# A change to a kernel

A Trainium2 kernel in raw Bass. Each change is traced through the code before it is run; then its result is given, and at the end why.

## The inputs

From the reference program:

~~~python
D_MODEL = 1024
BATCH = 1
SEQ = 512
DEPTH = 2
GRID_W = 64
CTX_LEN = 256
D_FF = 4 * D_MODEL
N_MOD = 6
MLA_HEADS = 8
QK_NOPE = 64
QK_ROPE = 32
QK_DIM = QK_NOPE + QK_ROPE
V_DIM = 64
MLA_WIDTH = MLA_HEADS * V_DIM
Q_LORA = 256
KV_LORA = 128
AXIS_DIM = QK_ROPE // 2
ROPE_THETA = 10000.0
Q_BLOCK = 128
SM_SCALE = 1.0 / math.sqrt(QK_DIM)
CONF_WIDTH = 256
CONF_K = 31
SC_WIDTH = 256
SC_K = 3
MIX_WIDTH = MLA_WIDTH + CONF_WIDTH + SC_WIDTH
Q_END = Q_LORA
KV_START = Q_END
KV_END = KV_START + KV_LORA
ROPE_END = KV_END + QK_ROPE
CONF_END = ROPE_END + 2 * CONF_WIDTH
IN_WIDTH = CONF_END + 3 * SC_WIDTH
EPS = 1e-6
DEPTH_2 = 1
HEAD_DIM = 64
ROPE_DIMS = HEAD_DIM // 4
ROPE_THETA_2 = 500000.0
NORM_EPS = 1e-6
NEG_INF = -1e30
NSA_HEADS = 8
NSA_KV_GROUPS = 2
NSA_Q_PER_KV = NSA_HEADS // NSA_KV_GROUPS
CMP_BLOCK = 32
CMP_STRIDE = 16
CMP_HIDDEN = 256
SLC_BLOCK = 64
SLC_TOPN = 16
FORCE_SCORE = 1e3
WIN = 512
NSA_QBLOCK = 64
DIL_PATTERNS = ((128, 1), (512, 4), (2048, 16))
def setup_inputs(seed=0):
    out = dict(first_inputs(seed))
    for name, value in second_inputs(seed + 1).items():
        if name != "x":
            out[name + "_2"] = value
    return out
def setup_inputs(seed=0):
    import zlib
    import numpy as np
    out = dict(_drawn_inputs(seed))
    spreads = {}
    factors = {'g_q': 4.124,
     'conf_dw_b': 3.534,
     'conf_ln_b': 4.733,
     'norm1_g_2': 4.546,
     'nsa_q_norm_2': 8.0,
     'nsa_k_norm_2': 8.0,
     'cmp_pe_k_2': 6.522,
     'dil_q_norm_2': 8.0,
     'dil_k_norm_2': 8.0,
     'cmp_pe_v_2': 6.922,
     'norm2_g_2': 8.0}
    for name, (base, spread) in spreads.items():
        noise = np.random.default_rng([zlib.crc32(name.encode()), seed]).standard_normal(out[name].shape)
        drawn = base * np.exp(spread * noise) if base else spread * noise
        out[name] = __import__('jax').numpy.asarray(drawn.astype(out[name].dtype))
    for name, factor in factors.items():
        out[name] = (out[name] * factor).astype(out[name].dtype)
    return out
~~~

## The kernel

This version passes the check below. Parts that the changes do not touch are left out, as marked.

~~~python
from contextlib import ExitStack
import numpy as np
import concourse.bass as bass
from concourse import mybir
ALU = mybir.AluOpType
ACT = mybir.ActivationFunctionType
AX = mybir.AxisListType
F32 = mybir.dt.float32
FR = mybir.dt.float32r
U32 = mybir.dt.uint32
# ... lines 11 to 17 stand in the diff
SM = 1.0 / float(np.sqrt(np.float64(96)))
G_PRE, G_POST, G_PRE2, G_POST2, G_Q, G_KV, DW_B, LN_G, LN_B, G_BR, CW, SW, B_MOD = (
    0, 8, 16, 24, 32, 34, 35, 37, 39, 41, 49, 111, 117)
# ... lines 21 to 24 left out
NAT = [slice(128 * i, 128 * i + 128) for i in range(4)]
STRIDED = [slice(a, 512, 4) for a in range(4)]
PART_OF = {event: part for part, events in {
    "att_products": ("k_mm", "q_mm", "v_mm", "rot", "scores", "turned", "values", "pair", "turned_sums", "center"),
    "sparse_products": ("hid_mm", "hidt_mm", "kz_mm", "vcm_mm", "gate_mm", "bones", "rot2", "bs_mm", "bt_mm", "ns_mm", "nt_mm", "no_mm"),
# ... lines 30 to 36 stand in the diff
    "sparse_evicted": ("bs_exp", "ptc", "ns_exp", "ns_turned", "yn"),
    "dilated_evicted": ("mg", "ds_exp", "ds_turned", "yd"),
    "route_evicted": ("qp", "keys", "g_exp", "chosen", "g"),
    "mix_evicted": ("z_act", "m_hi", "y", "relu", "act_hi", "down0"),
    "peer_evicted": ("gelu", "w_hi", "pd0"),
# ... lines 42 to 48 stand in the diff
    "head_rows": ("rope_scaled", "rope_sin", "rope_cos", "rope_add", "blocks"),
    "sparse_rows": ("bs_masked", "bs_max", "bs_less", "bs_sum", "bs_recip", "bs_gate", "bs_gated", "bs_ready",
                    "ns_max", "ns_negmax", "ns_recip", "ns_gate", "ns_ready"),
# ... lines 52 to 63 left out
class Engine:
    def __init__(self, k, e):
        self.k, self.e, self.seen, self.recent, self.split_to = k, e, {}, None, -1
    def wait_ge(self, name, key):
        if self.k.counting:
            return
        part = PART_OF.get(name, name)
        s = self.k.signals[part]
        value = s.at[name, key]
        if self.seen.get(part, 0) < value:
            self.seen[part] = value
            self.e.wait_ge(s.sem, value)
    def done(self, name, key, step=1):
        part = PART_OF.get(name, name)
        s = self.k.signals.get(part)
        if s is None:
            s = self.k.signals[part] = Signal(self.k.nc.alloc_semaphore(f"s_{part}"), step)
        s.value += step
        assert self.k.counting or s.at[name, key] == s.value, (name, key)
        s.at[name, key] = s.value
        if step == 1:
            self.recent = (name, key)
        return s.sem, step
# ... lines 87 to 94 left out
class Ring:
# ... lines 96 to 100 left out
    def take(self, eng, key, *ends):
        i, before = self.free.pop(0)
        for end in before:
            eng.wait_ge(*end)
        self.at[key] = self.bufs[i]
        if ends:
            self.free.append((i, ends))
        else:
            self.held[key] = i
        return self.bufs[i]
    def give(self, key, *ends):
        self.free.append((self.held.pop(key), ends))
    def of(self, key):
        return self.at.get(key, self.bufs[0])
class Linear:
    def __init__(self, name, nslab, K, ncol, segs, hh, hl, ready, ends, side=1, order=None):
        self.name, self.nslab, self.K, self.ncol, self.hh, self.hl = name, nslab, K, ncol, hh, hl
        self.segs = segs if callable(segs) else lambda c: segs
# ... lines 119 to 130 left out
def span(segs):
    return min(s for s, _ in segs), max(s + n for s, n in segs)
# ... lines 133 to 145 left out
    k.X = new("X", [128, 8, 768])
    k.Y = new("Y", [128, 8, 768])
# ... lines 148 to 152 left out
    k.td = [new(f"TD{i}", [128, 768]) for i in range(2)]
    k.rs = [new(f"RS{i}", [128, 768]) for i in range(2)]
    k.epsc = new("epsc", [128, 1])
    k.ident = new("ident", [128, 128])
    k.ones = new("ones", [128, 128])
# ... lines 158 to 164 left out
    k.mrow = [new(f"mrow{i}", [128, 256]) for i in range(2)]
    k.csil = new("csil", [128, 48])
    k.AB = new("AB", [128, 6, 8, 2])
# ... lines 168 to 194 left out
    k.ACC = new("ACC", [128, UW - 32])
# ... lines 196 to 333 left out
def which(s0):
    return 0 if s0 < 512 else 1
def landed_slab(n):
    return f"slab{n % 2}", n
def sync_send(k, sp, n):
    if n >= len(k.plan):
        return
    name, i, split, src = k.plan[n]
# ... lines 342 to 346 left out
    sp.e.dma_start(k.stage[n % 2][:, 0:src.shape[-1]], src).then_inc(*sp.landed(f"slab{n % 2}", n))
# ... lines 348 to 373 left out
def tensor_mod(k, pe, l, s):
    if s < 24:
# ... lines 376 to 380 left out
        for kk in range(8):
            q = 32 * (kk % 4)
            mm = pe.e.matmul(p[q:q + 32, 0:256], k.csil[:, 2 * kk:2 * kk + 32], w[:, kk, :], start=(kk < 4), stop=(kk >= 4),
                             tile_position=(0, q))
# ... lines 385 to 391 left out
        mm = pe.e.transpose(p[:, 512 + 128 * j:640 + 128 * j], k.mrow[s % 2][:, 128 * j:128 * j + 128], k.ident[:, :])
    mm.then_inc(*pe.done("mod_col", (l, s)))
    k.psum.give(("mod", l, s), ("mod_set", (l, s)))
def scalar_mod(k, act, l, s):
# ... lines 396 to 402 left out
    act.e.activation(k.mrow[s % 2][:, :], p[:, 0:256], ACT.Copy).then_inc(*act.done("mod_row", (l, s)))
# ... lines 404 to 408 left out
def vector_mod_close(k, dve, l, s):
# ... lines 410 to 412 left out
    dve.e.tensor_reduce(m, p[:, 512:768].rearrange("p (c g r) -> p c r g", c=2, g=4)[:, :, 0:2, :], AX.X,
                        ALU.add).then_inc(*dve.done("mod_sum", (l, s)))
    dve.wait_ge("mod_sum", (l, s))
    dve.e.tensor_tensor(
        m, m, k.cols[l][:, o:o + 2].rearrange("p (c v) -> p c v", v=1).broadcast_to([128, 2, 2]),
        ALU.add).then_inc(*dve.done("mod_set", (l, s)))
def vector_scales(k, dve, l, dst, m, g, plus):
    dve.wait_ge("mod_set", (l, 4 * m + 3))
    for v in range(2):
        dve.e.scalar_tensor_tensor(k.AB[:, dst, :, v], k.MODs[l][:, 8 * m:8 * m + 8, v], plus, k.cols[l][:, g:g + 8],
                                   ALU.add, ALU.mult).then_inc(*dve.done("scale", (l, dst, v)))
# ... lines 424 to 430 stand in the diff
        mods = [m for s in begun for m in k.mods[L.name, s]] + (mods if not begun else [])
        out = {c: ring.take(pe, (L.name, c), *L.ends(c)) for c in g}
        each = len(g) > 1 and (L.K == 8 or len(g) == 4)
        parts = [L.order] if len(g) == 1 else [[kk] for kk in L.order] if each else [L.order[:-1], L.order[-1:]]
        for part in parts:
            if len(g) == 2 and len(part) == 1 and part[0] == L.order[L.K // 2]:
                while mods:
                    tensor_mod(k, pe, *mods.pop(0)[1:])
            for c in g:
# ... lines 440 to 443 left out
                cs = slice(128 * (c % L.per), 128 * (c % L.per) + 128)
                for kk in part:
                    first, last = kk == L.order[0], kk == L.order[-1]
                    pe.wait_ge(*L.ready(kk))
                    for (s0, sn) in L.segs(c):
                        o, z = out[c][:, s0:s0 + sn], slice(s0, s0 + sn)
# ... lines 450 to 484 left out
def scalar_square(k, act, name, c, src, a, b, squares=None):
    t = (squares or k.TA).take(act, (name, c), ("stat", (name, c)))
    act.e.activation(t[:, a:b], src[:, a:b], ACT.Square).then_inc(*act.done("square", (name, c)))
def scalar_square_summed(k, act, name, c, src, a, b):
    t = k.TA.take(act, (name, c), ("sq_sum", (name, c + 1)) if c < 7 else ("stat", (name, 7)))
    act.e.activation(t[:, a:b], src[:, a:b], ACT.Square).then_inc(*act.done("square", (name, c)))
def vector_square_sum(k, dve, name, c, a, b):
    t, before = k.TA.of((name, c)), k.TA.of((name, c - 1))
    dve.wait_ge("square", (name, c))
    if c > 1:
        dve.wait_ge("sq_sum", (name, c - 1))
    dve.e.tensor_tensor(t[:, a:b], t[:, a:b], before[:, a:b], ALU.add).then_inc(*dve.done("sq_sum", (name, c)))
def tensor_stat_sum(k, pe, name, segs, ring=None):
    ring = ring or k.psum
    p, t = ring.take(pe, ("stat", name), ("rstd_ln", name)), k.TA.of((name, 7))
    pe.wait_ge("sq_sum", (name, 7))
    for (s0, sn) in segs:
        mm = pe.e.matmul(p[:, s0:s0 + sn], k.ones[:, :], t[:, s0:s0 + sn], start=True, stop=True)
    mm.then_inc(*pe.done("stat", (name, 7)))
def tensor_stat(k, pe, name, c, n, segs, ring=None, squares=None, keep=False):
    ring, squares = ring or k.psum, squares or k.TA
    if c == 0:
        ring.take(pe, ("stat", name))
    p, t = ring.of(("stat", name)), squares.of((name, c))
    pe.wait_ge("square", (name, c))
    for (s0, sn) in segs:
        mm = pe.e.matmul(p[:, s0:s0 + sn], k.ones[:, :], t[:, s0:s0 + sn], start=(c == 0), stop=(c == n - 1))
    mm.then_inc(*pe.done("stat", (name, c)))
    if c == n - 1 and not keep:
        ring.give(("stat", name), ("rstd_ln", name))
# ... lines 515 to 517 left out
def scalar_rstd_log(k, act, name, n, D, segs, ring, *ends):
# ... lines 519 to 521 left out
    act.wait_ge("stat", (name, n - 1))
    act.e.activation(r[:, a:b], p[:, a:b], ACT.Ln, bias=k.epsc[:, 0:1], scale=1.0 / D).then_inc(*act.done("rstd_ln", name))
def scalar_rstd_root(k, act, name, segs):
    a, b = span(segs)
    r = k.RS.of(name)
    act.wait_ge("rstd_ln", name)
    act.e.activation(r[:, a:b], r[:, a:b], ACT.Exp, scale=-0.5).then_inc(*act.done("rstd", name))
def scalar_norm_split(k, act, name, n, segs, shift, hh, *free):
    for c in range(n):
        for (s0, sn) in segs:
            z = slice(s0, s0 + sn)
            t = k.TD.of((name, c))
            act.wait_ge("norm_t", (name, c, s0))
            for end in free:
                act.wait_ge(*end)
            if shift:
                act.e.activation(hh[:, c, z], t[:, z], ACT.Identity, bias=shift(c, s0)).then_inc(
# ... lines 539 to 541 left out
def vector_norm_split(k, dve, name, src, segs, scale, shift, hh, hl, *free):
    def low(c):
        t = k.TD.of((name, c))
        for (s0, sn) in segs:
            z = slice(s0, s0 + sn)
# ... lines 547 to 550 left out
            i = dve.e.scalar_tensor_tensor(hl[:, c, z], t[:, z], b, hh[:, c, z].bitcast(F32), ALU.add, ALU.subtract)
        i.then_inc(*dve.done("norm_lo", (name, c)))
    r = k.RS.of(name)
    for c, s in enumerate(src):
        t = k.TD.take(dve, (name, c), ("norm_lo", (name, c)))
        dve.wait_ge("rstd", name)
        for (s0, sn) in segs:
            z = slice(s0, s0 + sn)
            dve.e.scalar_tensor_tensor(t[:, z], s[:, z], scale(c, s0), r[:, z], ALU.mult, ALU.mult).then_inc(
                *dve.done("norm_t", (name, c, s0)))
        if c > 0:
            low(c - 1)
# ... lines 563 to 592 stand in the diff
    for (s0, sn) in segs:
        n, o = sn // 4, 192 * (1 - i) + s0 // 4
        for q in range(4):
# ... lines 596 to 610 stand in the diff
    t, p = k.TA.take(act, ("roots", y), ("rows_mm", x)), k.psum.of(("moments", y))
    act.wait_ge("moments", (y, 7))
# ... lines 613 to 628 stand in the diff
    t, p = k.TA.of(("roots", y)), k.psum.of(("moments", y))
    r, u = t[:, 192:192 + n], t[:, 384:384 + n]
    dve.wait_ge("root1", y)
    dve.e.reciprocal(r, t[:, 0:n]).then_inc(*dve.done("inverse1", y))
    dve.wait_ge("inverse1", y)
    dve.e.tensor_tensor(u, r, p[:, MOMENTS[1]:MOMENTS[1] + n], ALU.mult).then_inc(*dve.done("gains", (y, 0)))
    dve.wait_ge("gains", (y, 0))
    dve.e.scalar_tensor_tensor(u, p[:, MOMENTS[2]:MOMENTS[2] + n], 2.0, u, ALU.mult, ALU.add).then_inc(*dve.done("gains", (y, 1)))
# ... lines 637 to 643 stand in the diff
def vector_add_norm_split(k, dve, names, segs, gain, scale, shift, hh, hl, *free):
    y, x = names
    a, b = span(segs)
    ry, rx = k.RS.of(y), k.RS.of(x)
    def low(c):
        u = k.TD.of((x, c))
        for (s0, sn) in segs:
            z = slice(s0, s0 + sn)
# ... lines 652 to 654 left out
            i = dve.e.scalar_tensor_tensor(hl[:, c, z], u[:, z], shift(c, s0) if shift else 0.0, hh[:, c, z].bitcast(F32),
                                           ALU.add, ALU.subtract)
        i.then_inc(*dve.done("norm_lo", (x, c)))
    for c in range(8):
        t = k.TD.take(dve, (y, c), ("x_new", (y, c)))
        dve.wait_ge("rstd", y)
        for (s0, sn) in segs:
            z = slice(s0, s0 + sn)
            dve.e.scalar_tensor_tensor(t[:, z], k.Y[:, c, z], gain(c, s0), ry[:, z], ALU.mult, ALU.mult).then_inc(
                *dve.done("norm_t", (y, c, s0)))
        dve.wait_ge("norm_t", (y, c, segs[-1][0]))
        dve.e.tensor_tensor(k.X[:, c, a:b], k.X[:, c, a:b], t[:, a:b], ALU.add).then_inc(*dve.done("x_new", (y, c)))
# ... lines 667 to 669 left out
        dve.wait_ge("rstd", x)
        dve.wait_ge("x_new", (y, c))
        for (s0, sn) in segs:
            z = slice(s0, s0 + sn)
            dve.e.scalar_tensor_tensor(u[:, z], k.X[:, c, z], scale(c, s0), rx[:, z], ALU.mult, ALU.mult).then_inc(
                *dve.done("norm_t", (x, c, s0)))
    low(7)
def vector_norm_in_place(k, dve, name, src, segs, gain, key):
    a, b = span(segs)
    r = k.RS.of(name)
    dve.wait_ge("rstd", name)
# ... lines 681 to 683 left out
def sync_start(k, sp, io):
    sp.e.dma_start(k.X[:, :, 0:512], io["xT"]).then_inc(*sp.landed("x_lat"))
    sp.e.dma_start(k.X[:, :, 512:768], io["ctxT"]).then_inc(*sp.landed("x_ctx"))
def pool_start(k, pool, io):
    pool.e.dma_start(k.ident[:, :], io["ident"]).then_inc(*pool.landed("ident"))
    pool.e.dma_start(k.ones[:, :], io["ones"]).then_inc(*pool.landed("ones"))
# ... lines 690 to 696 left out
def vector_start(k, dve):
    dve.e.memset(k.epsc[:, :], EPS).then_inc(*dve.done("eps", 0))
# ... lines 699 to 703 left out
    dve.e.tensor_tensor(k.fold[:, :], k.ident[:, 0:64], k.ident[:, 64:128], ALU.add).then_inc(*dve.done("fold", 0))
    for s in range(8):
        vector_mod(k, dve, 0, s)
def scalar_start(k, act):
# ... lines 708 to 717 left out
    for c in range(8):
        scalar_square(k, act, ("x", 0), c, k.X[:, c, :], 0, 768)
def tensor_start(k, pe):
    pe.wait_ge("ident", 0)
    pe.wait_ge("ones", 0)
# ... lines 723 to 729 stand in the diff
    return lambda c, s0: k.MODs[l][:, 8 * m + c, which(s0):which(s0) + 1]
def padded(buf, c, s0, sn):
    o = 16 if s0 == 0 else 16 + 512 + 16
# ... lines 733 to 735 left out
def z_linear(k, l):
    return Linear(("w_in", l), 7, 8, 256, lambda c: [LAT, CTX] if c < 2 else both(l), k.HH, k.HL,
                  lambda kk: ("norm_lo", (("x", l), kk)), lambda c: [z_event(l, Z_KINDS[c])], 4 if l else 2)
def tensor_z(k, pe, l):
    segs = both(l)
    for c in tensor_linear(k, pe, z_linear(k, l)):
        if c == 6:
            tensor_stat(k, pe, ("kvn", l), 0, 1, [LAT, CTX], None, k.ZS)
# ... lines 744 to 749 left out
            pe.e.matmul(p[0:96, 0:512], k.rotM[:, :], k.KR[:, 0:512], start=True, stop=True).then_inc(*pe.done("rot", (l, "k")))
def scalar_z(k, act, l):
    if l == 1:
# ... lines 753 to 758 stand in the diff
    for c in scalar_linear(k, act, L):
        a, b = span(L.segs(c))
        kind, p = Z_KINDS[c], k.psum.of((L.name, c))
        if kind[0] in "ac":
            continue
        if kind[0] in "gh":
# ... lines 765 to 784 left out
        if kind == "g1":
            rows = [(("kvn", l), 128, [LAT, CTX], ("kv_normed", l)), (("qn", l), 256, both(l), ("q_normed", l))]
            for name, D, segs, end in rows:
                scalar_rstd_log(k, act, name, 1 if D == 128 else 2, D, segs, k.psum, end)
            for name, D, segs, end in rows:
                scalar_rstd_root(k, act, name, segs)
def vector_z(k, dve, l):
# ... lines 792 to 795 left out
    if l == 0:
        vector_scales(k, dve, 0, 0, 1, G_PRE, 1.0)
        dve.wait_ge("scale", (0, 0, 1))
# ... lines 799 to 804 stand in the diff
        if kind[0] not in "ac":
            continue
# ... lines 807 to 810 left out
        for (s0, sn) in L.segs(c):
            i = dve.e.tensor_tensor(padded(dst, j, s0, sn), p[:, s0:s0 + sn], g[:, s0:s0 + sn], ALU.mult)
        i.then_inc(*dve.done("z_dve", (l, kind)))
        if kind == "a1":
            col, segs = k.cols[l], both(l)
            vector_norm_in_place(k, dve, ("kvn", l), [k.ZKV[:, :]], [LAT, CTX], lambda c: col[:, G_KV + c:G_KV + c + 1],
                                 ("kv_normed", l))
            vector_norm_in_place(k, dve, ("qn", l), [k.ZQ[:, j, :] for j in range(2)], segs,
                                 lambda c: col[:, G_Q + c:G_Q + c + 1], ("q_normed", l))
# ... lines 820 to 840 left out
    scored, turned, outs, pairs, head, done = [], [], [], [], [], 0
# ... lines 842 to 895 left out
def tensor_att(k, pe, l):
    segs = both(l)
    if l == 0:
        tensor_mod_close(k, pe, 0, 21)
    for kind, u in att_order(l):
        if kind == "head":
            tensor_head(k, pe, l, *u)
        elif kind == "v":
            p = k.psum.take(pe, ("v", l, u), ("v", (l, u)))
            pe.wait_ge("kv_normed", l)
# ... lines 906 to 925 left out
        elif kind == "values":
# ... lines 927 to 932 left out
            for b in range(nb):
                for half in range(2):
                    t = nb * half + b
                    mm = pe.e.matmul(o[64 * half:64 * half + 64, q0:q0 + 128], k.V[:, k0 // 128 + t, 64 * h:64 * h + 64],
                                     ptb[:, 128 * t:128 * t + 128], start=(b == 0), stop=(b == nb - 1),
                                     tile_position=(0, 64 * half))
# ... lines 939 to 941 left out
        elif kind == "pair":
# ... lines 943 to 945 left out
            for (s0, sn) in segs:
                for half in range(2):
                    mm = pe.e.matmul(p[64 * half:64 * half + 64, s0:s0 + sn], k.fold[:, :],
                                     k.OT.of((l, 2 * u + half))[:, s0:s0 + sn], start=True, stop=True,
                                     tile_position=(0, 64 * half))
# ... lines 951 to 953 left out
            for q in range(nq):
                for half in range(2):
                    n = nq * (2 * u + half) + q
                    mm = pe.e.matmul(p[64 * half:64 * half + 64, 128 * q:128 * q + 128],
                                     k.MX[:, 1, n:n + 1].broadcast_to([128, 64]), k.ident[:, :], start=True, stop=True,
                                     tile_position=(0, 64 * half))
# ... lines 960 to 979 left out
def tensor_head(k, pe, l, h, part):
    segs = both(l)
    if part == 0:
        p = k.psum.take(pe, ("kh", l, h), ("k_head", (l, h)))
        pe.wait_ge("kv_normed", l)
        pe.wait_ge(f"wkv{l}", 0)
        for (s0, sn) in (LAT, CTX):
            mm = pe.e.matmul(p[:, s0:s0 + sn], k.WKV[:, 128 * h:128 * h + 128], k.ZKV[:, s0:s0 + sn], start=True, stop=True)
        mm.then_inc(*pe.done("k_mm", (l, h)))
    elif part == 1:
        p = k.psum.take(pe, ("qh", l, h), ("q_head", (l, h)))
        pe.wait_ge("q_normed", l)
        pe.wait_ge(f"wq{l}", 0)
        for (s0, sn) in segs:
# ... lines 994 to 1002 left out
def scalar_att(k, act, l):
    segs = both(l)
    a, b = span(segs)
    act.wait_ge(*z_linear(k, l).end)
    for kind, u in att_order(l):
# ... lines 1008 to 1010 left out
        elif kind == "head":
            h, part = u
# ... lines 1013 to 1019 left out
            elif part == 1:
                qb = k.QR.take(act, (l, h), end)
                act.wait_ge("q_mm", (l, h))
                act.e.activation(qb[:, a:b], k.psum.of(("qh", l, h))[0:96, a:b], ACT.Copy,
                                 scale=SM).then_inc(*act.done("q_head", (l, h)))
# ... lines 1025 to 1039 left out
        elif kind == "pair":
            act.wait_ge("turned_sums", (l, u))
            act.e.activation(k.Y[:, u, a:b], k.psum.of(("sums", l, u))[:, a:b], ACT.Copy).then_inc(*act.done("sum_rows", (l, u)))
# ... lines 1043 to 1059 left out
        elif u[0] == "silu":
            for j in range(2):
                act.wait_ge("conf_normed", (l, j))
                act.e.activation(k.Y[:, 4 + j, a:b], k.Y[:, 4 + j, a:b], ACT.Silu,
                                 bias=k.cols[l][:, LN_B + j:LN_B + j + 1]).then_inc(*act.done("silu", (l, j)))
    act.mark(f"att{l}")
def vector_att(k, dve, l):
    segs = both(l)
# ... lines 1068 to 1079 left out
    for kind, u in att_order(l):
# ... lines 1081 to 1098 left out
        elif u[0] == "tap":
            _, i, j, t = u
            buf, taps, w0 = ((k.U, 31, CW), (k.CH, 3, SW))[i]
            src = buf[:, j, 16 + t - taps // 2:16 + t - taps // 2 + n]
# ... lines 1103 to 1124 left out
        elif u[0] == "centered":
            dve.wait_ge("center", l)
            for j in range(2):
                dve.e.scalar_tensor_tensor(k.Y[:, 4 + j, a:b], k.psum.of(("center", l))[:, a:b], -1.0 / 256,
                                           k.Y[:, 4 + j, a:b], ALU.mult, ALU.add).then_inc(*dve.done("centered", (l, j)))
        elif u[0] == "normed":
            r = k.RS.of(("conf", l))
            dve.wait_ge("rstd", ("conf", l))
# ... lines 1133 to 1140 left out
def vector_rope(k, dve, buf, place, key):
# ... lines 1142 to 1148 left out
    dve.e.tensor_tensor(buf[:, 0:512], buf[:, 0:512], t[0:96, 0:512], ALU.add).then_inc(*dve.done("roped", key))
def pool_att(k, pool, io, l):
# ... lines 1151 to 1153 left out
    pool.wait_ge("norm_lo", (("x", l), 7))
    pool.e.dma_start(k.WQ[:, :, :], io["w_q_b"][l]).then_inc(*pool.landed(f"wq{l}"))
def o_linear(k, l):
    return Linear(("w_o", l), 4, 8, 256, both(l), k.HH, k.HL,
                  lambda kk: ("m_lo", (l, kk)) if kk >= 4 else ("norm_lo", (("att", l), kk)),
                  lambda c: [("y", (l, c))], 2, [4, 5, 6, 7, 0, 1, 2, 3])
def up_linear(k, l, g):
    return Linear(("up", l, g), 2, 8, 256, both(l), k.HH, k.HL, lambda kk: ("norm_lo", (("mlp", l), kk)),
                  lambda c: [("relu", (l, g, c))], 4 if g == 0 else 1)
def down_linear(k, l, g):
    return Linear(("down", l, g), 2, 4, 512, both(l), k.AHm, k.ALm, lambda kk: ("act_lo", (l, g, kk)),
# ... lines 1165 to 1187 stand in the diff
def scalar_mix(k, act, l):
    segs = both(l)
    a, b = span(segs)
    act.wait_end(f"att{l}", "pe", "dve", "act")
    for c in range(4, 8):
        for (s0, sn) in segs:
            z = slice(s0, s0 + sn)
            act.wait_ge("branch", (l, 6))
            act.e.activation(k.HH[:, c, z], k.Y[:, c, z], ACT.Copy).then_inc(*act.done("m_hi", (l, c, s0)))
    scalar_rstd(k, act, ("att", l), 4, 512, segs, k.psum, norm_end(("att", l), 4, segs))
    scalar_norm_split(k, act, ("att", l), 4, segs, None, k.HH)
# ... lines 1199 to 1211 stand in the diff
        U = up_linear(k, l, g)
        for c in scalar_linear(k, act, U):
            t = k.TA.take(act, (U.name, c), ("act_lo", (l, g, c)))
# ... lines 1215 to 1220 left out
        D = down_linear(k, l, g)
        for c in scalar_linear(k, act, D):
            if g == 0:
                act.wait_ge("chunk", (D.name, c))
                act.wait_ge("x_new", (("y", l), 7))
# ... lines 1226 to 1235 stand in the diff
    act.mark(f"layer{l}")
def vector_mix(k, dve, l):
# ... lines 1238 to 1260 stand in the diff
    for g in range(8):
        U = up_linear(k, l, g)
        for c in vector_linear(k, dve, U):
            t = k.TA.of((U.name, c))
# ... lines 1265 to 1271 left out
        D = down_linear(k, l, g)
        for c in vector_linear(k, dve, D):
            if g > 0:
                dve.wait_ge("chunk", (D.name, c))
                dve.wait_ge("down0" if g == 1 else "down", (l, g - 1, c))
# ... lines 1277 to 1291 stand in the diff
        vector_add_norm_split(k, dve, residual(l, 1), segs, lambda c, s0: k.last_gain[:, c:c + 1],
                              lambda c, s0: k.cols2[:, C_N1 + c:C_N1 + c + 1], None, k.HH2, k.HL2)
    dve.mark(f"layer{l}")
# ... lines 1295 to 1335 left out
def scalar_rope_raw(k, act, key, src):
    if key[0] not in ("q", "kc"):
        k.OB.take(act, key, out_end(key))
    act.e.activation(head_rows(k, key), src, ACT.Copy).then_inc(*act.done("rope_raw", key))
def scalar_rope_square(k, act, key):
# ... lines 1341 to 1343 left out
    act.e.activation(t[:, 0:n], head_rows(k, key), ACT.Square).then_inc(*act.done("rope_sq", key))
def scalar_rope_roots(k, act, keys):
    n = 31 if keys and keys[0][0] == "kc" else 512
    for key in keys:
        r, p = k.RS.take(act, key, ("rope_add", key)), k.psn.of(("bones", key))
        act.wait_ge("bones", key)
        act.e.activation(r[:, 0:n], p[:, 0:n], ACT.Ln, bias=k.epsc[:, 0:1], scale=1.0 / 64).then_inc(*act.done("rope_ln", key))
    for key in keys:
        r = k.RS.of(key)
        act.wait_ge("rope_ln", key)
        act.e.activation(r[:, 0:n], r[:, 0:n], ACT.Exp, scale=-0.5).then_inc(*act.done("rope_rstd", key))
# ... lines 1355 to 1398 left out
def pool_heads(k, pool, io):
# ... lines 1400 to 1408 left out
    pool.wait_ge("x_new", (("ymlp", 1), 7))
# ... lines 1410 to 1414 left out
    L = z2_linear(k)
# ... lines 1416 to 1433 left out
    L = z2_linear(k)
# ... lines 1435 to 1471 left out
    L = z2_linear(k)
# ... lines 1473 to 1614 left out
        L = dqk_linear(k, hp)
# ... lines 1616 to 1671 left out
    for kind, u in piece:
# ... lines 1673 to 1715 left out
    for kind, u in piece:
# ... lines 1717 to 1745 left out
def vector_nsa(k, dve, piece):
    for kind, u in piece:
        if kind == "block_scores":
# ... lines 1749 to 1759 left out
            dve.e.tensor_tensor(pcv, p[:, 0:256].rearrange("p (h c) -> p h c", h=8)[:, :, 0:31], msk,
                                ALU.add).then_inc(*dve.done("bs_masked", u))
            dve.wait_ge("bs_masked", u)
            dve.e.tensor_reduce(cst[:, 0, :], pcv, AX.X, ALU.max).then_inc(*dve.done("bs_max", u))
# ... lines 1764 to 1766 left out
            dve.e.tensor_reduce(cst[:, 1, :], pcv, AX.X, ALU.add).then_inc(*dve.done("bs_sum", u))
# ... lines 1768 to 1830 left out
def scalar_gates(k, act):
    dil = dil_order()
    L = mg_linear(k)
# ... lines 1834 to 1837 left out
    for c in scalar_linear(k, act, L):
        ob = k.OBm.take(act, c, (f"ob{c % 2}", ("mg", c)))
        act.wait_ge("chunk", (L.name, c))
        act.e.activation(ob, k.psn.of((L.name, c))[:, 0:512], ACT.Tanh, scale=0.5).then_inc(*act.done("mg", c))
# ... lines 1842 to 1884 left out
    for kind, u in piece:
# ... lines 1886 to 1910 left out
def scalar_dil(k, act, piece):
    for kind, u in piece:
        hp, a, j = u
        if kind == "scores":
            pb, m = k.DPb.of(u), k.dsms.of(u)
            act.wait_ge("ds_negmax", u)
            act.e.activation(pb[:, :], pb[:, :], ACT.Exp, bias=m[:, 3:4], accum_out=m[:, 1:2]).then_inc(
# ... lines 1918 to 1927 left out
    for kind, u in piece:
# ... lines 1929 to 1970 left out
def scalar_merge(k, act):
# ... lines 1972 to 1974 left out
    for c in (4, 5, 0, 1, 2, 3):
        act.wait_ge("yn", (3, 7))
        act.wait_ge("yd", (1, 3, 1))
        act.e.activation(k.YH[:, c, :], k.Y[:, c, 0:512], ACT.Copy).then_inc(*act.done("y_hi", c))
    for c in scalar_linear(k, act, dil_up_linear(k)):
        pass
    for c in scalar_linear(k, act, nsa_up_linear(k)):
        act.wait_ge("upm", c)
        act.e.activation(k.HH2[:, c, :], k.UP[:, c, :], ACT.Copy, scale=0.5).then_inc(*act.done("um_hi", c))
# ... lines 1984 to 1987 left out
def vector_merge(k, dve):
# ... lines 1989 to 1991 left out
    for c in (4, 5, 0, 1, 2, 3):
        dve.wait_ge("y_hi", c)
        dve.e.tensor_tensor(k.YL[:, c, :], k.Y[:, c, 0:512], k.YH[:, c, :].bitcast(F32), ALU.subtract).then_inc(
# ... lines 1995 to 2004 left out
    for c in vector_linear(k, dve, nsa_up_linear(k)):
# ... lines 2006 to 2008 left out
        dve.e.scalar_tensor_tensor(gb[:, :], gb[:, :], 1.0, k.psn.of(("up_nsa", c))[:, 0:512], ALU.add, ALU.mult).then_inc(
# ... lines 2010 to 2012 left out
        dve.e.tensor_tensor(k.UP[:, c, :], k.UP[:, c, :], gb[:, :], ALU.add).then_inc(*dve.done("upm", c))
# ... lines 2014 to 2016 left out
    for c in vector_linear(k, dve, o2_linear(k)):
        dve.wait_ge("chunk", ("w_o2", c))
        dve.e.tensor_tensor(k.X[:, c, 0:512], k.X[:, c, 0:512], k.psn.of(("w_o2", c))[:, 0:512], ALU.add).then_inc(
# ... lines 2020 to 2038 left out
    L = q_linear(k)
# ... lines 2040 to 2054 left out
    for kind, tt, i in pieces:
# ... lines 2056 to 2079 left out
    for kind, tt, i in pieces:
# ... lines 2081 to 2107 left out
def vector_top16(k, dve, src, tmp, mx, ix, key):
    dve.e.max(mx[:, 0:8], src).then_inc(*dve.done("first8", key))
    dve.wait_ge("first8", key)
    dve.e.max_index(ix[:, 0:8], mx[:, 0:8], src)
    dve.e.match_replace(tmp, mx[:, 0:8], src, -3e38).then_inc(*dve.done("rest", key))
# ... lines 2113 to 2116 left out
def vector_route(k, dve, pieces):
    for kind, tt, i in pieces:
# ... lines 2119 to 2134 left out
        elif kind == "choose" and 9 <= i <= 16:
# ... lines 2136 to 2139 left out
            dve.e.tensor_tensor(k.CAND[:, h, :, :], sa, sb, ALU.add).then_inc(*dve.done("sums", (tt, h)))
# ... lines 2141 to 2143 left out
        elif kind == "choose" and i == 17:
# ... lines 2145 to 2149 left out
            dve.e.tensor_tensor(gv, k.M2[:, :, :], k.M2[:, :, 0:1].broadcast_to([128, 8, 16]), ALU.subtract).then_inc(
# ... lines 2151 to 2157 left out
            dve.e.tensor_reduce(k.sg[:, 0, :], gv, AX.X, ALU.add).then_inc(*dve.done("g_sum", tt))
# ... lines 2159 to 2174 left out
        elif kind == "choose" and i in (19, 21):
# ... lines 2176 to 2184 left out
            dve.e.tensor_reduce(k.EE[:, c, :], k.CAND[:, :, :, :].rearrange("p h a b -> p (h a) b"), AX.X,
                                ALU.add).then_inc(*dve.done("picked", (tt, c)))
def pool_route(k, pool, io, pieces):
    for kind, tt, i in pieces:
# ... lines 2189 to 2207 left out
    for kind, tt, i in pieces:
# ... lines 2209 to 2330 left out
def scalar_late(k, act):
    for g in range(32):
# ... lines 2333 to 2340 left out
        L = p_linear(k, g)
        for c in scalar_linear(k, act, L):
            if g == 0:
                act.wait_ge("chunk", (L.name, c))
                act.e.activation(k.Y[:, c, 0:512], k.psn.of((L.name, c))[:, 0:512], ACT.Copy).then_inc(
# ... lines 2346 to 2348 left out
def vector_late(k, dve):
    for g in range(32):
# ... lines 2351 to 2354 left out
        L = p_linear(k, g)
        for c in vector_linear(k, dve, L):
            if g > 0:
                dve.wait_ge("chunk", (L.name, c))
                dve.wait_ge("pd0" if g == 1 else "pd", (g - 1, c))
                dve.e.tensor_tensor(k.Y[:, c, 0:512], k.Y[:, c, 0:512], k.psn.of((L.name, c))[:, 0:512], ALU.add).then_inc(
                    *dve.done("pd", (g, c)))
            if g == 31:
                dve.wait_ge("pd", (g, c))
                dve.e.tensor_tensor(k.X[:, c, 0:512], k.X[:, c, 0:512], k.Y[:, c, 0:512], ALU.add).then_inc(
# ... lines 2365 to 2395 left out
def sync_late(k, sp, io):
    for n in range(k.slab_of[("u", NPRE - 1), 0] + 5, len(k.plan)):
        sync_send(k, sp, n)
    for c in range(8):
# ... lines 2400 to 2402 left out
        sp.e.dma_start(io["out"][:, c, :], k.X[:, c, 0:512]).then_inc(*sp.landed(f"out{c % 4}", c))
# ... lines 2404 to 2461 left out
def rings(k):
    k.rings = []
    def ring(bufs):
        k.rings.append(Ring(bufs))
        return k.rings[-1]
    k.psum = ring(k.ps)
    k.psw, k.psn = ring(k.ps[0:2]), ring([p[:, z:z + 512] for p in k.ps[2:4] for z in (0, 512)])
    k.TA, k.TD, k.RS = ring(k.ta), ring(k.td), ring(k.rs)
# ... lines 2470 to 2484 left out
        for ring in k.rings:
# ... lines 2486 to 2502 left out
def tables():
# ... lines 2504 to 2524 left out
    cc, ss = rope2(end)
# ... lines 2526 to 2645 left out
~~~

## The check

Each version is built for the chip and then run in the instruction-level simulator with its race detector on. The run must end, and the outputs must be finite and agree with the reference within bounds. A version can fail by a data race, a semaphore race, a deadlock, NaN or inf, wrong values, a read of memory that it has not written, or a refusal by the build. The simulator fills memory that was never written with NaN and refuses most reads of bytes that still belong to an earlier tile.

## Change 1, to the kernel above

~~~diff
--- before.py
+++ after.py
@@ -11,7 +11,7 @@
 EPS = 1e-6
 NEG = -1e30
 LAT = (0, 512)
-MOMENTS = (0, 192, 512, 704)
+MOMENTS = (0, 192, 512)
 CTX = (512, 256)
 SLAB = 2048
 NPRE = 22
@@ -30,7 +30,7 @@
     "dilated_products": ("ds_mm", "dt_mm", "do_mm"),
     "route_products": ("keys_mm", "chosen_mm", "g_mm"),
     "mod_products": ("mod_mm", "mod_col"),
-    "rms_rows": ("square", "rstd_ln", "rstd", "root1", "root2"),
+    "rms_rows": ("square", "rstd_ln", "xx", "rstd", "root1", "root2"),
     "sums": ("moments", "rows_mm"),
     "att_evicted": ("k_head", "q_head", "v", "p_exp", "p_turned", "o_out", "sum_rows", "silu"),
     "heads_evicted": ("kvc", "rope_raw", "rope_sq", "rope_ln", "rope_rstd", "vsw", "gate_rows", "gate", "dv", "hid_rows", "hid", "kz", "vcm"),
@@ -42,7 +42,7 @@
     "merge_evicted": ("y_hi", "um_hi"),
     "zeros": ("eps", "csil_zeroed", "fold", "zeroed", "kv_zeroed", "pc_zeroed", "kd_zeroed"),
     "scaled": ("scale", "scale_sq", "gains", "cols_scaled", "mod_sum", "mod_set"),
-    "normed": ("norm_t", "norm_lo", "x_new", "sq_sum", "xy", "inverse1", "inverse2", "summed", "kv_normed", "q_normed", "branch"),
+    "normed": ("norm_t", "norm_lo", "x_new", "sq_sum", "xy", "inverse1", "inverse2", "summed", "xx_kept", "kv_normed", "q_normed", "branch"),
     "convolved": ("tap", "conv", "centered", "conf_normed"),
     "att_rows": ("row_max", "recip", "o_scaled", "rope_s", "rope_c", "roped", "kr_copy"),
     "mix_rows": ("z_dve", "m_lo", "relu_sq", "act_lo", "down"),
@@ -424,7 +424,7 @@
 def vector_scale_squares(k, dve, l, d):
     dve.wait_ge("scale", (l, d, 1))
     dve.e.tensor_tensor(k.AB[:, 4 + d // 2, :, :], k.AB[:, d, :, :], k.AB[:, d, :, :], ALU.mult).then_inc(
-        *dve.done("scale_sq", d + 4 * l))
+        *dve.done("scale_sq", (l, d)))
 def tensor_linear(k, pe, L, ring=None):
     ring = ring or k.psum
     for begun, g in L.groups():
@@ -563,30 +563,56 @@
     low(len(src) - 1)
 def norm_end(name, n, segs):
     return "norm_t", (name, n - 1, segs[-1][0])
-def tensor_moments(k, pe, names, d, c, segs):
-    y, x = names
-    if c == 0:
-        k.psum.take(pe, ("moments", y))
-    p = k.psum.of(("moments", y))
-    pe.wait_ge("square", (x, c))
-    pe.wait_ge("square", (y, c))
-    pe.wait_ge("xy", (y, c))
-    pe.wait_ge("scale_sq", d + 4 * y[1])
-    src = [k.TA.of((y, c))] * 2 + [k.TD.of(("xy", y, c)), k.RS.of((x, c))]
-    for m, o in enumerate(MOMENTS):
+def scalar_y_squares(k, act, y, d, c, segs):
+    a, b = span(segs)
+    act.wait_ge("scale", (y[1], d, 1))
+    over = ("sq_sum", (y, c + 1)) if c < 6 else ("moments", (y, c))
+    t = k.TA.take(act, ("yy", y, c), over)
+    act.e.activation(t[:, a:b], k.Y[:, c, a:b], ACT.Square).then_inc(*act.done("square", ("yy", y, c)))
+    if c < 7:
+        t = k.RS.take(act, ("gy", y, c), over)
         for (s0, sn) in segs:
-            v, n, o = which(s0), sn // 4, o + s0 // 4
-            if m in (1, 2):
-                w = k.AB[:, (4 + d // 2) if m == 1 else d, c, v:v + 1].broadcast_to([128, 32])
-            else:
-                w = k.ones[:, 0:32]
-            for q in range(4):
-                mm = pe.e.matmul(p[32 * q:32 * q + 32, o:o + n], w, src[m][:, s0 + n * q:s0 + n * q + n],
-                                 start=(c == 0 and m % 2 == 0 and s0 == 0),
-                                 stop=(c == 7 and m % 2 == 1 and s0 == segs[-1][0]), tile_position=(0, 32 * q))
-    mm.then_inc(*pe.done("moments", (y, c)))
-    if c == 7:
-        k.psum.give(("moments", y), ("summed", y))
+            z, v = slice(s0, s0 + sn), which(s0)
+            i = act.e.activation(t[:, z], k.Y[:, c, z], ACT.Square, scale=k.AB[:, d, c, v:v + 1])
+        i.then_inc(*act.done("square", ("gy", y, c)))
+def vector_xy(k, dve, y, d, c, segs):
+    dve.wait_ge("scale", (y[1], d, 1))
+    t = k.TD.take(dve, ("xy", y, c), ("sq_sum", (y, c + 1)) if c < 6 else ("moments", (y, c)))
+    for (s0, sn) in segs:
+        z, v = slice(s0, s0 + sn), which(s0)
+        if c < 7:
+            i = dve.e.scalar_tensor_tensor(t[:, z], k.X[:, c, z], k.AB[:, d, c, v:v + 1], k.Y[:, c, z], ALU.mult, ALU.mult)
+        else:
+            i = dve.e.tensor_tensor(t[:, z], k.X[:, c, z], k.Y[:, c, z], ALU.mult)
+    i.then_inc(*dve.done("xy", (y, c)))
+def vector_sums(k, dve, y, c, a, b):
+    dve.wait_ge("xy", (y, c))
+    dve.wait_ge("square", ("yy", y, c))
+    dve.wait_ge("square", ("gy", y, c))
+    if c > 1:
+        dve.wait_ge("sq_sum", (y, c - 1))
+    for kind, ring in (("xy", k.TD), ("yy", k.TA), ("gy", k.RS)):
+        t, before = ring.of((kind, y, c)), ring.of((kind, y, c - 1))
+        i = dve.e.tensor_tensor(t[:, a:b], t[:, a:b], before[:, a:b], ALU.add)
+    i.then_inc(*dve.done("sq_sum", (y, c)))
+def tensor_moments(k, pe, y, d, l, segs):
+    p = k.psum.take(pe, ("moments", y), ("summed", y))
+    pe.wait_ge("scale_sq", (l, d))
+    for c in (6, 7):
+        if c == 6:
+            pe.wait_ge("sq_sum", (y, 6))
+        for m, o in enumerate(MOMENTS):
+            if c == 7:
+                pe.wait_ge(*(("xy", (y, 7)) if m == 2 else ("square", ("yy", y, 7))))
+            src = k.TD.of(("xy", y, c)) if m == 2 else k.RS.of(("gy", y, 6)) if m == 1 and c == 6 else k.TA.of(("yy", y, c))
+            for (s0, sn) in segs:
+                v, n, z = which(s0), sn // 4, o + s0 // 4
+                w = k.AB[:, (4 + d // 2, d)[m - 1], 7, v:v + 1].broadcast_to([128, 32]) if c == 7 and m > 0 else k.ones[:, 0:32]
+                for q in range(4):
+                    mm = pe.e.matmul(p[32 * q:32 * q + 32, z:z + n], w, src[:, s0 + n * q:s0 + n * q + n],
+                                     start=(c == 6 and m != 1 and s0 == 0), stop=(c == 7 and m > 0 and s0 == segs[-1][0]),
+                                     tile_position=(0, 32 * q))
+        mm.then_inc(*pe.done("moments", (y, c)))
 def tensor_rows(k, pe, names, i, segs):
     p, t = k.psum.take(pe, ("rows", names[i]), ("rstd", names[i])), k.TA.of(("roots", names[0]))
     pe.wait_ge(("inverse1", "inverse2")[i], names[0])
@@ -596,15 +622,7 @@
             mm = pe.e.matmul(p[:, s0 + n * q:s0 + n * q + n], k.ident[:, 32 * q:32 * q + 1].broadcast_to([128, 128]),
                              t[:, o:o + n], start=True, stop=True)
     mm.then_inc(*pe.done("rows_mm", names[i]))
-def scalar_x_square(k, act, names, c, a, b):
-    y, x = names
-    t = k.RS.take(act, (x, c), ("moments", (y, c)))
-    act.e.activation(t[:, a:b], k.X[:, c, a:b], ACT.Square).then_inc(*act.done("square", (x, c)))
-def scalar_y_square(k, act, names, c, a, b):
-    y, x = names
-    t = k.TA.take(act, (y, c), ("moments", (y, c)))
-    act.e.activation(t[:, a:b], k.Y[:, c, a:b], ACT.Square).then_inc(*act.done("square", (y, c)))
-def scalar_roots(k, act, names, segs, slab):
+def scalar_roots(k, act, names, segs, slab, ss):
     y, x = names
     a, b = span(segs)
     n = (b - a) // 4
@@ -613,16 +631,13 @@
     act.e.activation(t[:, 0:n], p[:, 0:n], ACT.Sqrt, bias=k.epsc[:, 0:1], scale=1.0 / 1024).then_inc(*act.done("root1", y))
     scalar_split(k, act, slab)
     act.wait_ge("summed", y)
-    act.e.activation(t[:, 576:576 + n], t[:, 384:384 + n], ACT.Sqrt, bias=k.epsc[:, 0:1],
+    act.e.activation(t[:, 576:576 + n], ss[:, 0:n], ACT.Sqrt, bias=k.epsc[:, 0:1],
                      scale=1.0 / 1024).then_inc(*act.done("root2", y))
     for name in names:
         r = k.RS.take(act, name, norm_end(name, 8, segs))
         act.wait_ge("rows_mm", name)
         act.e.activation(r[:, a:b], k.psum.of(("rows", name))[:, a:b], ACT.Copy).then_inc(*act.done("rstd", name))
-def vector_xy(k, dve, names, c, a, b):
-    t = k.TD.take(dve, ("xy", names[0], c), ("moments", (names[0], c)))
-    dve.e.tensor_tensor(t[:, a:b], k.X[:, c, a:b], k.Y[:, c, a:b], ALU.mult).then_inc(*dve.done("xy", (names[0], c)))
-def vector_roots(k, dve, names, segs, slab):
+def vector_roots(k, dve, names, segs, slab, xx, ss):
     y, x = names
     a, b = span(segs)
     n = (b - a) // 4
@@ -637,7 +652,7 @@
     dve.wait_ge("gains", (y, 1))
     dve.e.tensor_tensor(u, u, r, ALU.mult).then_inc(*dve.done("gains", (y, 2)))
     dve.wait_ge("gains", (y, 2))
-    dve.e.tensor_tensor(u, u, p[:, MOMENTS[3]:MOMENTS[3] + n], ALU.add).then_inc(*dve.done("summed", y))
+    dve.e.tensor_tensor(ss[:, 0:n], u, xx[:, 0:n], ALU.add).then_inc(*dve.done("summed", y))
     dve.wait_ge("root2", y)
     dve.e.reciprocal(t[:, 0:n], t[:, 576:576 + n]).then_inc(*dve.done("inverse2", y))
     vector_split(k, dve, slab)
@@ -723,7 +738,8 @@
     for s in range(8):
         tensor_mod(k, pe, 0, s)
     for c in range(8):
-        tensor_stat(k, pe, ("x", 0), c, 8, [LAT, CTX])
+        tensor_stat(k, pe, ("x", 0), c, 8, [LAT, CTX], keep=True)
+    k.psum.give(("stat", ("x", 0)), ("xx", 0))
 def gain_of(k, d):
     return lambda c, s0: k.AB[:, d, c, which(s0):which(s0) + 1]
 def shift_of(k, l, m):
@@ -753,6 +769,12 @@
         act.wait_end("layer0", "pe")
     else:
         scalar_rstd(k, act, ("x", 0), 8, 1024, [LAT, CTX], k.psum, norm_end(("x", 0), 8, [LAT, CTX]))
+        r, p = k.RS.take(act, "xx", ("xx_kept", 0)), k.psum.of(("stat", ("x", 0)))
+        for (s0, sn) in (LAT, CTX):
+            for q in range(4):
+                z, n = slice(32 * q, 32 * q + 32), sn // 4
+                i = act.e.activation(r[z, s0 // 4:s0 // 4 + n], p[z, s0 + n * q:s0 + n * q + n], ACT.Copy)
+        i.then_inc(*act.done("xx", 0))
         act.wait_ge("mod_set", (0, 7))
         scalar_norm_split(k, act, ("x", 0), 8, [LAT, CTX], shift_of(k, 0, 0), k.HH)
     L = z_linear(k, l)
@@ -799,6 +821,9 @@
         dve.wait_ge("mod_set", (0, 7))
         vector_norm_split(k, dve, ("x", 0), [k.X[:, c, :] for c in range(8)], [LAT, CTX], gain_of(k, 0), shift_of(k, 0, 0),
                           k.HH, k.HL)
+        dve.wait_ge("xx", 0)
+        dve.wait_ge("norm_lo", (("x", 0), 7))
+        dve.e.tensor_copy(k.td[1][:, 256:448], k.RS.of("xx")[:, 0:192]).then_inc(*dve.done("xx_kept", 0))
     L = z_linear(k, l)
     for c in vector_linear(k, dve, L):
         kind, p = Z_KINDS[c], k.psum.of((L.name, c))
@@ -1165,23 +1190,23 @@
                   lambda c: [("down0" if g == 0 else "down", (l, g, c))], 4 if g == 0 else 2)
 def residual(l, part):
     return (("y", l), ("mlp", l)) if part == 0 else (("ymlp", l), ("x", l + 1))
+def x_squares(k, l, part):
+    return k.mrow[part] if l else k.ACC
 def second_slab(k, name):
     return k.slab_of[name, max(i for n, i in k.slab_of if n == name)] + 2
 def tensor_mix(k, pe, l):
     segs = both(l)
     for c in tensor_linear(k, pe, o_linear(k, l)):
-        if c > 0:
-            tensor_moments(k, pe, residual(l, 0), 1, c - 1, segs)
-    tensor_moments(k, pe, residual(l, 0), 1, 7, segs)
+        pass
+    tensor_moments(k, pe, ("y", l), 1, l, segs)
     for i in range(2):
         tensor_rows(k, pe, residual(l, 0), i, segs)
     for g in range(8):
         for c in tensor_linear(k, pe, up_linear(k, l, g)):
             pass
         for c in tensor_linear(k, pe, down_linear(k, l, g)):
-            if g == 7 and c > 0:
-                tensor_moments(k, pe, residual(l, 1), 3, c - 1, segs)
-    tensor_moments(k, pe, residual(l, 1), 3, 7, segs)
+            pass
+    tensor_moments(k, pe, ("ymlp", l), 3, l, segs)
     for i in range(2):
         tensor_rows(k, pe, residual(l, 1), i, segs)
     pe.mark(f"layer{l}")
@@ -1199,13 +1224,12 @@
     act.e.preload_act_table_set("sqrt_and_others")
     L = o_linear(k, l)
     for c in scalar_linear(k, act, L):
-        scalar_x_square(k, act, residual(l, 0), c, a, b)
         act.wait_ge("chunk", (L.name, c))
         act.wait_ge("norm_lo", (("att", l), 3))
         act.e.activation(k.Y[:, c, a:b], k.psum.of((L.name, c))[:, a:b], ACT.Copy).then_inc(*act.done("y", (l, c)))
         act.wait_ge("y", (l, c))
-        scalar_y_square(k, act, residual(l, 0), c, a, b)
-    scalar_roots(k, act, residual(l, 0), segs, second_slab(k, L.name))
+        scalar_y_squares(k, act, ("y", l), 1, c, segs)
+    scalar_roots(k, act, residual(l, 0), segs, second_slab(k, L.name), x_squares(k, l, 1))
     act.wait_ge("mod_set", (l, 23))
     scalar_norm_split(k, act, ("mlp", l), 8, segs, shift_of(k, l, 3), k.HH, L.end)
     for g in range(8):
@@ -1226,10 +1250,9 @@
                 act.e.activation(k.Y[:, c, a:b], k.psum.of((D.name, c))[:, a:b], ACT.Copy).then_inc(
                     *act.done("down0", (l, 0, c)))
             if g == 7:
-                scalar_x_square(k, act, residual(l, 1), c, a, b)
                 act.wait_ge("down", (l, 7, c))
-                scalar_y_square(k, act, residual(l, 1), c, a, b)
-    scalar_roots(k, act, residual(l, 1), segs, second_slab(k, D.name))
+                scalar_y_squares(k, act, ("ymlp", l), 3, c, segs)
+    scalar_roots(k, act, residual(l, 1), segs, second_slab(k, D.name), x_squares(k, l + 1, 0))
     if l == 0:
         act.wait_ge("mod_set", (1, 7))
     scalar_norm_split(k, act, ("x", l + 1), 8, segs, shift_of(k, 1, 0) if l == 0 else None, (k.HH, k.HH2)[l])
@@ -1238,23 +1261,30 @@
     segs = both(l)
     a, b = span(segs)
     dve.wait_end(f"att{l}", "pe", "act")
+    if l == 0:
+        dve.wait_ge("xx_kept", 0)
+        dve.e.tensor_copy(k.ACC[:, 0:192], k.td[1][:, 256:448]).then_inc(*dve.done("xx_kept", 1))
     for c in range(4, 8):
         for (s0, sn) in segs:
             z = slice(s0, s0 + sn)
             dve.wait_ge("m_hi", (l, c, s0))
             i = dve.e.tensor_tensor(k.HL[:, c, z], k.Y[:, c, z], k.HH[:, c, z].bitcast(F32), ALU.subtract)
         i.then_inc(*dve.done("m_lo", (l, c)))
+    if l == 0:
+        dve.wait_ge("xx_kept", 1)
     vector_norm_split(k, dve, ("att", l), [k.Y[:, c, :] for c in range(4)], segs,
                       lambda c, s0: k.cols[l][:, G_BR + c:G_BR + c + 1], None, k.HH, k.HL)
     vector_scales(k, dve, l, 1, 2, G_POST, 0.0)
     vector_scale_squares(k, dve, l, 1)
     L = o_linear(k, l)
     for c in vector_linear(k, dve, L):
+        if c > 1:
+            vector_sums(k, dve, ("y", l), c - 1, a, b)
         dve.wait_ge("y", (l, c))
-        vector_xy(k, dve, residual(l, 0), c, a, b)
+        vector_xy(k, dve, ("y", l), 1, c, segs)
     vector_scales(k, dve, l, 2, 4, G_PRE2, 1.0)
     dve.wait_ge("scale", (l, 2, 1))
-    vector_roots(k, dve, residual(l, 0), segs, second_slab(k, L.name))
+    vector_roots(k, dve, residual(l, 0), segs, second_slab(k, L.name), x_squares(k, l, 0), x_squares(k, l, 1))
     vector_add_norm_split(k, dve, residual(l, 0), segs, gain_of(k, 1), gain_of(k, 2), shift_of(k, l, 3), k.HH, k.HL, L.end)
     vector_scales(k, dve, l, 3, 5, G_POST2, 0.0)
     vector_scale_squares(k, dve, l, 3)
@@ -1277,15 +1307,17 @@
                 dve.e.tensor_tensor(k.Y[:, c, a:b], k.Y[:, c, a:b], k.psum.of((D.name, c))[:, a:b], ALU.add).then_inc(
                     *dve.done("down", (l, g, c)))
             if g == 7:
+                if c > 1:
+                    vector_sums(k, dve, ("ymlp", l), c - 1, a, b)
                 dve.wait_ge("down", (l, 7, c))
-                vector_xy(k, dve, residual(l, 1), c, a, b)
+                vector_xy(k, dve, ("ymlp", l), 3, c, segs)
     if l == 0:
         vector_scales(k, dve, 1, 0, 1, G_PRE, 1.0)
         dve.wait_ge("scale", (1, 0, 1))
     else:
         dve.e.tensor_copy(k.last_gain[:, :], k.AB[:, 3, :, 0]).then_inc(*dve.done("gains", ("last", 0)))
         dve.wait_ge("gains", ("last", 0))
-    vector_roots(k, dve, residual(l, 1), segs, second_slab(k, D.name))
+    vector_roots(k, dve, residual(l, 1), segs, second_slab(k, D.name), x_squares(k, l, 1), x_squares(k, l + 1, 0))
     if l == 0:
         vector_add_norm_split(k, dve, residual(l, 1), segs, gain_of(k, 3), gain_of(k, 0), shift_of(k, 1, 0), k.HH, k.HL)
     else:
~~~

### Trace

**Step 1. Inventory, in diff order.**
- `MOMENTS` loses offset 704, leaving three column areas (0, 192, 512) of one PSUM slot.
- `PART_OF` adds `"xx"` to `rms_rows` and `"xx_kept"` to `normed`.
- The `scale_sq` key becomes `(l, d)`.
- `scalar_y_squares`, `vector_xy`, `vector_sums` and `tensor_moments` are new or rewritten. They touch rings TA, RS and TD, `k.AB`, and one psum slot.
- The X squares are removed. `scalar_roots` and `vector_roots` take `ss` and `xx` buffers.
- `tensor_start` keeps the x stat slot until `("xx", 0)`.
- `scalar_z` copies that slot into an RS buffer, and `vector_z` copies it to `k.td[1][:, 256:448]`.
- `x_squares` selects `k.ACC` or `k.mrow[part]`.
- `tensor_mix`, `scalar_mix` and `vector_mix` call the new pieces. `vector_mix` copies td[1] to ACC in layer 0.

**Step 2. Algebra.** The new X is x + r·g·y, so its square sum is xx + r·(2·Σgxy + r·Σg²y²). `vector_roots` forms u = r·M[1], then 2·M[2]+u, then times r, then adds `xx`. M[1] must be Σg²y² and M[2] Σgxy. For c<7 ACT squares with `scale=k.AB[:, d, c, v:v+1]`, giving g²y², and DVE forms (X·g)·Y. For c=7 the raw y² meets weight `AB[4 + d // 2]` and raw xy meets `AB[d]`, both at channel block 7. `(4 + d // 2, d)[m - 1]` gives slot 4 then 1 for d=1, and 5 then 3 for d=3. These match `scale_sq`. M[0] is y² with ones at both c. The sums agree.

**Step 3. Initial xx.** The stat matmuls use full ones weights, so each partition holds Σx² for every column. For LAT n=128: quadrant q copies columns 128q..128q+127 to 0..127. For CTX n=64: 512+64q onwards goes to 128..191. `tensor_moments` writes quadrant q at `o + s0 // 4` from source column `s0 + n * q`, the same layout. The input and output of each ACT copy start in the same quadrant.

**Step 4. Who frees the stat slot?** With `keep=True` it stays in `held`, then `give(..., ("xx", 0))`. The next taker waits for `xx`, issued by ACT after `rstd_ln` and before any z work. ACT needs only the stat and a second RS buffer for it. The following RS takes are `kvn` and `qn`; one waits for `("xx_kept", 0)`. DVE issues that after `norm_lo` 7, whose high halves ACT issues before z. No circle forms.

**Step 5. Ring trips of the sums, two buffers.**
- c=0: xy0 goes in slot A, ending at sq_sum 1.
- c=1: xy1 goes in B, ending at sq_sum 2. No sum is taken yet.
- c=2: `vector_sums(..., 1)` adds A into B and signals sq_sum 1. xy2 then takes A, waiting on sq_sum 1, already issued.
- c=5: sums 4, then xy5 waits on sq_sum 4 (the end of xy3).
- c=7: sums 6 releases slot 5, and xy7 takes it. xy6 holds the total until `("moments", (y, 6))`.

ACT's yy(c) waits for sq_sum c-1. DVE issues that in iteration c from squares c-1, before waiting for y(c), so ACT cannot be waiting on itself. gy runs to c=6 only, with gy6 ending at moments 6. `square gy` for c=7 is never waited for, since sums stop at 6. The slab work inside `scalar_linear` and `vector_linear` is left out, but the printed dependency never reaches a later chunk.

**Step 6. Ordering inside a sum.** Could DVE read a stale operand? It waits for `xy` c, both squares c, and `sq_sum` c-1. The increment sits on the last of three adds, and the previous sum is waited for, which the Trainium skill's vector page asks of a same-engine read-after-write. ACT's two segment squares likewise increment on the last, on a strict FIFO engine.

**Step 7. PSUM flags.** The slot spans columns 0..1023, two banks. `start` is c=6, m≠1, s0=0: m=0 clears bank A in each quadrant, and m=2 clears bank B. M[0] CTX (128..191) and M[1] (192..383) then find clear bits and overwrite. At c=7 all accumulate, with no further start. This is the first idiom of the Trainium skill's PSUM page: one `first_mm` per bank and quadrant, disjoint columns. `stop` falls on m=1 in A and m=2 in B. In layer 1 with LAT only, the same holds.

**Step 8. PE waits.** c=6 waits for sq_sum 6, covering all three totals. c=7 waits for yy7 for m=0 and 1, and for xy7 for m=2. AB readiness: `scale_sq` `(l, d)` follows `scale`. The slot is taken with end `("summed", y)`; rows take two others. `summed` needs no `rows_mm` of the second row, so there is no deadlock.

**Step 9. `scale` reads by ACT.** `("scale", (l, 1, 1))` is issued by DVE before its o loop and after the att norm split, whose ACT half precedes the o loop. For d=3 it is issued before the up/down loop. The pointer scale is a `[128, 1]` operand, legal for Square.

**Step 10. Carried buffers.** Layer 0 part 0 has xx=ACC and ss=ACC, an in-place elementwise add. Part 1 goes ACC → mrow[0]. Layer 1 goes mrow[0] → mrow[1] → mrow[0]. Widths are 192 in 256, and ACC is larger. ACT reads `ss` after `summed`, and DVE waits for `root2`.

Does a mod row overwrite mrow[0] after layer 0? `scalar_mod` writes `k.mrow[s % 2]`. The placement of layer 1's mods (`k.mods`) is left out. `tensor_mod_close` in `tensor_att` occurs only for l=0, which fits layer 1's mods finishing earlier, but this is not proved.

**Step 11. td[1] from z to mix.** The copy in waits for `norm_lo` 7, so the split's readers are past. At the mix, DVE copies td[1] to ACC, and `wait_ge("xx_kept", 1)` precedes the norm split that reuses TD. ACC's conv use is behind `wait_end` and later DVE work.

The open question is attention: does layer 0 write td[1] columns 256..447? `vector_rope` reads a temporary `t[0:96, 0:512]`, and its assignment is left out. If it were td[1], the values would be silently wrong. The printed attention lines name no TD take, and the offset 256 in one fixed buffer looks chosen around known users. No printed line settles it.

**Step 12. Removed pieces.** The moments matmuls within the linears are gone together with their takes. Names `(x, c)` and `(y, c)` in RS and TA have no remaining reader. `norm_end` still guards the RS rows.

**Step 13. Weighing.** No printed line yields a fault. The riskiest access is the stay in `k.td[1][:, 256:448]` through attention. Its ends are closed by `dve.wait_ge("norm_lo", (("x", 0), 7))` and `dve.wait_ge("xx_kept", 1)`, while its middle rests on unseen lines. The second risk is mrow[0] in layer 1. Either would show as wrong values. The forecast is a pass.

Verdict before the run: it passes the check (chance of passing: 73 in 100).

### Result

The version passed the check. It also gave the right result on a Trainium2 chip.

## Why change 1 passed

A near version failed with a data race:

~~~text
RaceCondition: Single-core race (core 0)
READ(AB_76) without proper synchronization with prior op WRITE(AB_76) which is DVE instruction #302, but this READ is only synchronized with DVE instructions through #301.
Prior Instruction I-23805 : DVE TensorScalarPtr out=[dt.float32@AB_76_set+16:[[96, 128], [2, 8]]] in=[dt.float32@MODs0_71_set+32:[[96, 128], [2, 8]], 0, dt.float32@cols0_69_set+8:[[165, 128], [1, 8]]] op0=AluOpType.add reverse0=False op1=AluOpType.mult reverse1=False apply_transpose=False is_tensor_scalar_addr=False is_scalar_tensor_tensor=True is_tensor_tensor_scan=False negate_second_output=False  update:S[s_scaled]++1
[cut]
~~~

From that version to this one:

~~~diff
--- before.py
+++ after.py
@@ -566,4 +566,5 @@
 def scalar_y_squares(k, act, y, d, c, segs):
     a, b = span(segs)
+    act.wait_ge("scale", (y[1], d, 1))
     over = ("sq_sum", (y, c + 1)) if c < 6 else ("moments", (y, c))
     t = k.TA.take(act, ("yy", y, c), over)
@@ -576,4 +577,5 @@
         i.then_inc(*act.done("square", ("gy", y, c)))
 def vector_xy(k, dve, y, d, c, segs):
+    dve.wait_ge("scale", (y[1], d, 1))
     t = k.TD.take(dve, ("xy", y, c), ("sq_sum", (y, c + 1)) if c < 6 else ("moments", (y, c)))
     for (s0, sn) in segs:
~~~

The risky new access is the ACT `Square` with `scale=k.AB[:, d, c, v:v + 1]`. Before the change only PE read those gains in the sums, behind `pe.wait_ge("scale_sq", ...)`. In this version `act.wait_ge("scale", (y[1], d, 1))` stands before that read; both `v` writes share the semaphore and the wait names the later one.

The near version lacked it. Its message gives the unordered write: `AB_76_set+16`, from `MODs0_71_set+32` and `cols0_69_set+8`. That is slot 1, `v` 0, made by `vector_scales(k, dve, l, 1, 2, G_POST, 0.0)` in layer 0. The reader is not named; it is likely ACT. DVE already waits for the same event in `vector_scale_squares`, so the added wait in `vector_xy` likely emits nothing. ACT's nearest earlier DVE wait there is `("norm_lo", (("att", l), 3))`, and DVE computes the scales directly after that norm split. That fits "only synchronized with DVE instructions through #301", likely the final `norm_lo`, with #302 the first scale write.

The rule comes from the message and from a skill page: engines run independently and are ordered only by semaphores. The `d` = 3 case without the wait was not run to a message.

The trace in hindsight. The nearest was step 9, which placed DVE's issue of `("scale", (l, 1, 1))` before the o loop but never quoted ACT's wait for it; issue by another engine orders nothing, so the real risk was left open. Step 5 assumed two TA buffers, whose list is left out; the two-buffer counts for TD and RS recount correctly. Step 10's "ACC is larger" and the layer 1 mod placement, and step 11's attention use of `k.td[1]`, rested on left-out lines, and "looks chosen around known users" was a guess. The pass in the simulator and the right result on the chip settle both doubts for this input: neither carried buffer was spoiled.

To carry over. When a change moves a read of a computed operand, here a per-partition scale, from one engine to another, check that the new reader's own queue waits for the last write of that operand or for something that follows it; the old reader's wait and the writer's early issue do not by themselves serve it.
